# A change to a kernel

A Trainium2 kernel in raw Bass. Each change is traced through the code before it is run; then its result is given, and at the end why.

## The inputs

From the reference program:

~~~python
D_MODEL = 1024
BATCH = 1
SEQ = 256
DEPTH = 2
GRID_W = 64
CTX_LEN = 256
D_MIX = D_MODEL
GROUP_W = D_MIX // 4
GLA_HEADS = 4
GLA_DV = GROUP_W // GLA_HEADS
GLA_DK = GLA_DV // 2
GLA_QK_W = GLA_HEADS * GLA_DK
GLA_GATE_RANK = 16
GLA_GATE_NORM = 16.0
GLA_CHUNK = 64
CONF_WIDTH = 31
SC_WIDTH = 3
POOL_WINDOWS = (2, 4, 8, 16)
POOL_GROUPS = 4
POOL_GW = GROUP_W // POOL_GROUPS
N_GROUPS = 4
EXPERTS_PER_GROUP = 8
N_EXPERTS = N_GROUPS * EXPERTS_PER_GROUP
TOP_K_INNER = 2
D_EXPERT = D_MODEL // 2
MOE_BLOCK = 256
NORM_EPS = 1e-6
IN_SPLITS = (GLA_QK_W, GLA_QK_W, GROUP_W, GROUP_W, GLA_GATE_RANK, GLA_GATE_RANK,
             2 * GROUP_W, GROUP_W, GROUP_W, GROUP_W, GROUP_W)
N_IN = 2 * GLA_QK_W + 2 * GLA_GATE_RANK + 8 * GROUP_W
kernel_name = 'hybrid_parallel_group_flow_block'
_drawn_inputs = setup_inputs
def setup_inputs(seed: int = 0) -> dict:
    key = jax.random.key(seed)
    keys = iter(jax.random.split(key, 32))
    def rnd(shape, scale):
        return jax.random.normal(next(keys), shape, jnp.float32) * scale
    L, D = DEPTH, D_MODEL
    return {
        'x': rnd((BATCH, SEQ, D), 1.0),
        'c': rnd((BATCH, D), 1.0),
        'ctx': rnd((BATCH, CTX_LEN, D), 1.0),
        'c_ctx': rnd((D,), 1.0),
        'w_mod': rnd((L, D, 6 * D), 0.5 * D ** -0.5),
        'b_mod': rnd((L, 6 * D), 0.02),
        'g_norm1': 1.0 + rnd((L, D), 0.05),
        'g_norm2': 1.0 + rnd((L, D), 0.05),
        'w_in': rnd((L, D, N_IN), D ** -0.5),
        'gla_w_gate_f': rnd((L, GLA_GATE_RANK, GLA_QK_W), GLA_GATE_RANK ** -0.5),
        'gla_b_gate_f': rnd((L, GLA_QK_W), 0.1),
        'gla_w_gate_b': rnd((L, GLA_GATE_RANK, GLA_QK_W), GLA_GATE_RANK ** -0.5),
        'gla_b_gate_b': rnd((L, GLA_QK_W), 0.1),
        'gla_g_out': 1.0 + rnd((L, GROUP_W), 0.05),
        'conf_w_dw': rnd((L, CONF_WIDTH, GROUP_W), CONF_WIDTH ** -0.5),
        'conf_b_dw': rnd((L, GROUP_W), 0.02),
        'conf_ln_g': 1.0 + rnd((L, GROUP_W), 0.05),
        'conf_ln_b': rnd((L, GROUP_W), 0.02),
        'sc_w_dw': rnd((L, SC_WIDTH, GROUP_W), SC_WIDTH ** -0.5),
        'pool_w': rnd((L, POOL_GROUPS, POOL_GW, POOL_GW), POOL_GW ** -0.5),
        'pool_scale': 1.0 + rnd((L, GROUP_W), 0.1),
        'w_out': rnd((L, D_MIX, D), D_MIX ** -0.5),
        'router_w_group': rnd((L, D, N_GROUPS), D ** -0.5),
        'router_b_group': rnd((L, N_GROUPS), 0.01),
        'router_w_expert': rnd((L, D, N_EXPERTS), D ** -0.5),
        'router_b_expert': rnd((L, N_EXPERTS), 0.01),
        'expert_w_in': rnd((L, N_EXPERTS, D, 2 * D_EXPERT), D ** -0.5),
        'expert_w_out': rnd((L, N_EXPERTS, D_EXPERT, D), D_EXPERT ** -0.5),
        'g_final': 1.0 + rnd((D,), 0.05),
    }
def setup_inputs(seed=0):
    import zlib
    import numpy as np
    out = dict(_drawn_inputs(seed))
    spreads = {}
    factors = {'c_ctx': 2.983,
     'gla_w_gate_f': 2.752,
     'gla_b_gate_f': 5.475,
     'gla_w_gate_b': 3.403,
     'gla_b_gate_b': 8.0,
     'gla_g_out': 5.184,
     'conf_b_dw': 5.134,
     'conf_ln_g': 5.796,
     'conf_ln_b': 21.34,
     'router_b_group': 14.404,
     'router_b_expert': 21.91,
     'pool_scale': 3.177}
    for name, (base, spread) in spreads.items():
        noise = np.random.default_rng([zlib.crc32(name.encode()), seed]).standard_normal(out[name].shape)
        drawn = base * np.exp(spread * noise) if base else spread * noise
        out[name] = jnp.asarray(drawn.astype(out[name].dtype))
    for name, factor in factors.items():
        out[name] = (out[name] * factor).astype(out[name].dtype)
    return out
~~~

## The kernel

This version passes the check below. Parts that the changes do not touch are left out, as marked.

~~~python
import numpy as np
from contextlib import ExitStack
import concourse.bass as bass
from concourse import mybir
ALU = mybir.AluOpType
ACT = mybir.ActivationFunctionType
F32 = mybir.dt.float32
BF16 = mybir.dt.bfloat16
I32 = mybir.dt.int32
U32 = mybir.dt.uint32
AX_X = mybir.AxisListType.X
P = 128
D = 1024
KT = D // P
DEPTH = 2
SEQ = 256
CTX = 256
XT_TILES = SEQ // P
TILES = (SEQ + CTX) // P
GRID_W = 64
ROWS = SEQ // GRID_W
# ... lines 22 to 34 left out
NG = 4
# ... lines 36 to 41 left out
QTR = D // 4
MAX_BLOCKS = 64
# ... lines 44 to 50 left out
WIN = [(C_CONF, C_SC), (C_SC, C_XP), (C_XP, N_IN), (C_Q, C_G), (C_G, C_CONF)]
PADW = 8
# ... lines 53 to 63 stand in the diff
    if name == "w_out":
        return a.reshape(DEPTH, 2, 4, P, D)[:, ::-1].transpose(0, 1, 3, 2, 4).reshape(DEPTH, 2, P, 4 * D)
    if name == "expert_w_out":
        return a.reshape(DEPTH, NE, 4, P, D).transpose(0, 1, 3, 2, 4).reshape(DEPTH, NE, P, 4 * D)
# ... lines 68 to 71 left out
def _const_layout():
    at = 0
    for name, n in (("ident", P), ("ones", P), ("before", P), ("sel", 2), ("heads", HEADS), ("pair", 2), ("eps", 1), ("chunks", 2),
                    ("tok1", TILES), ("qrow", 1), ("rev4", NG), ("rev32", NE), ("thr", 2 * 16), ("expert", 1),
                    ("slot", P), ("block", MAX_BLOCKS), ("key", DEPTH),
# ... lines 77 to 115 left out
    key = np.tile(np.arange(P, dtype=np.float32)[:, None], (1, DEPTH))
# ... lines 117 to 119 left out
        for n, (e, at) in enumerate(FIXED[l].items()):
# ... lines 121 to 130 left out
    for g, win in enumerate(WINDOWS):
# ... lines 132 to 137 left out
def gla_steps(l):
    nt = layer_tiles(l)
    last = nt - 1
# ... lines 141 to 160 left out
def turned_jobs(name, i):
    return [((name, i, 0), "D"), ((name, i, 1), "D")]
def half_jobs(half):
    return [(("norm", 1, half, j), "AD"[j % 2]) for j in range(KT // 2)]
def scan_jobs(l, opened):
    readers = {"mod": "A", "next": "A", "o": "AD", "ty": "A", "out": "D", "pre": "D"}
    jobs = []
    for name, *args in gla_steps(l):
        if name == "scores":
            jobs += [(("score", args[0], 0), "D"), (("score", args[0], 1), "D")]
        elif name in ("modT", "nextT"):
# ... lines 172 to 174 left out
        elif name in ("rms", "modu"):
# ... lines 176 to 178 left out
        elif name != "pre" and not (name == "out" and opened):
            jobs.append(((name, *args), readers[name]))
    return jobs
def psum_jobs(l, opened=False):
    nt = layer_tiles(l)
    jobs = []
    norms = [(("norm", 0, k), "AD"[k % 2]) for k in range(KT)]
    gated = [(("cgate", 0), "A"), (("ca", 0), "D"), (("cgate", 1), "A"), (("ca", 1), "D")]
    if l == 0:
        quarters = [[(("mod", q), "A"), (("modT", q), "D")] for q in range(4)]
# ... lines 189 to 195 left out
    jobs += [(("scx", 0), "D"), (("scx", 1), "D"), (("pool", 0), "A"), (("pool", 1), "A")]
    jobs += [(("z",), "A")]
# ... lines 198 to 207 stand in the diff
    jobs += scan_jobs(l, opened)
    more = l + 1 < DEPTH
# ... lines 210 to 212 left out
    jobs += [(("next", 3), "A")] * more + [(("first", 0), ""), (("first", 1), "")]
    jobs += [(k, "") for k, _ in turned_jobs("nextT", 1)] * more + [(("lists",), "D"), (("tables",), "D")]
    return [((l,) + k, c) for k, c in jobs]
BANK_OF = {("blocks",): 1, ("next", 3): 2, ("first", 0): 4, ("first", 1): 5, ("nextT", 1, 0): 6, ("nextT", 1, 1): 7,
           ("lists",): 2,           ("tables",): 3}
class PsumJobs:
    def __init__(self, jobs):
        self.keys = [k for k, _ in jobs]
        self.readers = [c for _, c in jobs]
        self.at = {k: i for i, k in enumerate(self.keys)}
# ... lines 223 to 225 left out
        for c in self.readers:
            for x in c:
                n[x] += 1
            self.upto.append(dict(n))
        self.last = {}
        self.where = {}
        self.next = 0
    def lay_out(self, order):
        held = {b: -1 for b in range(8)}
        for key in order:
            i = self.at[key]
            b = BANK_OF.get(key[1:], min(held, key=held.get))
            self.where[key], self.last[key] = b, held[b]
            held[b] = i
class Ring:
    def __init__(self):
        self.count = [0] * 12
        self.where = {}
    def add(self, key, slot):
# ... lines 245 to 261 stand in the diff
ALWAYS = 4
WRITTEN_OUT = 9
# ... lines 264 to 272 left out
def build(nc, t_in, out):
    ctx = ExitStack()
    with ctx:
        def sb(name, shape, dt=F32):
            return ctx.enter_context(nc.sbuf_tensor(name, shape, dt))
        def sem(name):
            return ctx.enter_context(nc.semaphore(name))
        SLOT = 4 * D
        ring = sb("ring", [P, 6 * SLOT])
        X = sb("resid", [P, TILES, D])
        gates = sb("gates", [P, 2, D])
# ... lines 284 to 301 left out
        modv = sb("modv", [P, 2, 2, 2, KT])
        msb = sb("msb", [P, 1024])
        egate = sb("egate", [P, 2, QTR])
        gvec = sb("gvec", [P, 2, 2, KT])
# ... lines 306 to 314 left out
        banks = ctx.enter_context(nc.psum_tensor("bank", [P, 8, 512], F32))
# ... lines 316 to 331 left out
        slot = [ring[:, s * SLOT:(s + 1) * SLOT] for s in range(6)] + [states[:, :], work[:, 6144 - SLOT:], actT[:, :],
# ... lines 333 to 356 left out
        S = states[:, :].rearrange("p (i c n) -> p i c n", i=2, c=NCH)
# ... lines 358 to 364 left out
        ye = [work[:, 1280:1536], msb[:, 768:1024]]
        sel = work[:, 1536:2048]
        raw = msb[:, 0:256]
        xeT = msb[:, 256:512].rearrange("p (i n) -> p i n", i=2)
        sil = msb[:, 512:640].rearrange("p (i n) -> p i n", i=2)
        hT = msb[:, 640:768].rearrange("p (i n) -> p i n", i=2)
        gfin = gates[:, 1, :]
# ... lines 372 to 377 left out
        sm = Small()
        ss = sm(TILES)
        rstd = sm(TILES)
        sso = sm(TILES * HEADS)
# ... lines 382 to 388 stand in the diff
        pos = sm(2 * TILES).rearrange("p (j t) -> p j t", j=2)
        cnt = sm(17)
        ahead_of = sm(2)
        order_key = sm(1)
        blk = sm(2 * TILES).rearrange("p (j t) -> p j t", j=2)
        place = sm(2 * TILES).rearrange("p (j t) -> p j t", j=2)
# ... lines 395 to 406 left out
        first = work[:, 2048:2304].rearrange("p (t s) -> p t s", t=TILES)
# ... lines 408 to 410 left out
        made, read_a, read_d = sem("made"), sem("read_a"), sem("read_d")
        slot_ready = [sem(f"slot_ready{s}") for s in range(10)] + [sem("slot_in_parts_ready"), sem("second_slot_in_parts_ready")]
# ... lines 413 to 429 left out
        s_gvec = sem("gate_columns_ready")
# ... lines 431 to 463 left out
        b_gath = [[sem(f"b_gathered{l}_{b}") for b in range(2)] for l in range(DEPTH)]
        s_xg = sem("s_first_blocks_on_chip")
# ... lines 466 to 471 stand in the diff
        s_out = sem("stored")
        jobs = PsumJobs([j for l in range(DEPTH) for j in psum_jobs(l)])
        jobs.lay_out([k for l in range(DEPTH) for k, _ in psum_jobs(l, opened=True)])
        chunks = Ring()
        for l in range(DEPTH):
            for key, at in zip(stream(l), stream_slots(l)):
                chunks.add(key, at)
            for e in range(NE):
                for c in range(3):
                    chunks.add((l, "expert", e, c), chunk_slot(l, e, c))
        N_PAR = 21
        LAYER_T = [layer_tiles(l) for l in range(DEPTH)]
        def take(eng, l, *key):
            i = jobs.at[(l,) + key]
            eng.wait_ge(made, i + 1)
            return PS[jobs.where[(l,) + key]]
        def done(ins, who, l, *key):
            i = jobs.at[(l,) + key]
            jobs.taken[who].append(i)
            assert jobs.taken[who] == sorted(jobs.taken[who]) and jobs.upto[i][who] == len(jobs.taken[who]), key
            return ins.then_inc(read_a if who == "A" else read_d, 1)
        def got(eng, who, l, *key):
            eng.wait_ge(read_a if who == "A" else read_d, jobs.upto[jobs.at[(l,) + key]][who])
        def last_use(key):
            l, name, n = key
            if name == "mod":
                return key if key in jobs.at else (l - 1, "next", n)
# ... lines 499 to 504 stand in the diff
        wout = t_in["w_out"]
        def win(l, n):
            a, b = [P * KT * sum(v - u for u, v in WIN[0:i]) for i in (n, n + 1)]
            return t_in["w_in"][l, a:b].rearrange("(p k n) -> p k n", p=P, k=KT)
        ewin = t_in["expert_w_in"].rearrange("l e (p h k) n -> (l e) h p (k n)", h=2, k=4)
        ewout = t_in["expert_w_out"].rearrange("l e p (k n) -> (l e) p k n", k=4)
        def slot_view(key):
            s, _ = chunks.where[key]
            v = slot[s]
            if key[1] == "mod":
                return v.rearrange("p (k n) -> p k n", k=KT)
            if key[1] == "win":
# ... lines 517 to 520 left out
        def state_in(d, c):
            n = ORDER[d].index(c)
            return S[:, d, ORDER[d][n - 1], :] if n else S0
        def route(dve, link, tt, ts, stt, quarter, first_tokens, l, nt):
# ... lines 525 to 590 left out
            tt(first[:, 0:nt, :], mine[0][:, 0:nt, :], mine[1][:, 0:nt, :], ALU.add).then_inc(s_first, 1)
# ... lines 592 to 623 left out
                done(dve.tensor_copy(xtab[0:1, 0:3 * PLACES + 1], bank[0:1, 0:3 * PLACES + 1]), "D", l, "lists")
# ... lines 625 to 627 left out
                done(dve.tensor_copy(xrow[0:1, 0:3 * PLACES + 2], bank[0:1, 0:3 * PLACES + 2]), "D", l, "lists")
# ... lines 629 to 656 left out
        def blocks_of(eng, at):
            n = eng.value_load(xtab[0:1, bass.ds(at + PLACES, 1)], min_val=1, max_val=SEQ * 2 // BLK)
            first = eng.value_load(xtab[0:1, bass.ds(at, 1)], min_val=0, max_val=MAX_BLOCKS)
# ... lines 660 to 664 left out
        def load_modulation(eng, l):
            b = t_in["b_mod"][l].rearrange("(i p k) -> p i k", p=P, k=KT)
            eng.dma_start(bmod[:, :, :], b).then_inc(s_mpar[l], 16)
            eng.dma_start(gnorm[:, :], t_in["g_norm2"][l].rearrange("(p k) -> p k", k=KT)).then_inc(s_mpar[l], 16)
# ... lines 669 to 698 left out
        def _(sp):
            sp.dma_start(craw[:, 0, :], t_in["c"][0].rearrange("(p k) -> p k", k=KT)).then_inc(s_c, 16)
            sp.dma_start(craw[:, 1, :], t_in["c_ctx"].rearrange("(p k) -> p k", k=KT)).then_inc(s_c, 16)
            sp.dma_start(X[:, 0:XT_TILES, :], t_in["x"][0].rearrange("(t p) d -> p t d", p=P)).then_inc(s_in[0], 16)
            sp.dma_start(X[:, XT_TILES:, :], t_in["ctx"][0].rearrange("(t p) d -> p t d", p=P)).then_inc(s_in[1], 16)
            for l in range(DEPTH):
                def half_chunk(s, h):
# ... lines 706 to 711 left out
                    sp.dma_start(halves(s)[h], src).then_inc(slot_ready[s], 16)
                for local, key in enumerate(stream(l)):
                    s, _ = chunks.where[key]
                    n = key[2]
                    if local >= (2 if l else 6):
# ... lines 717 to 724 stand in the diff
                            of_30 = blocks_before(sp, NE - 1)
                        if s == 2:
                            sp.wait_ge(b_out[l - 1], of_29 + 0)
                        else:
                            sp.wait_ge(b_hid[l - 1], (of_29 if s < 2 else of_30) + 0)
                        sp.sem_inc(s_paced, 1)
                    dst = slot_view(key)
                    if key[1] == "mod":
                        src = wmod[key[0], n].rearrange("p (k n) -> p k n", k=KT)
                    elif key[1] == "win":
                        src = win(l, n)
                    else:
                        src = wout[l, n].rearrange("p (k n) -> p k n", k=4)
                    if key == (0, "win", 0):
# ... lines 739 to 747 stand in the diff
                        if l:
                            sp.wait_ge(s_xn, norm_base(l, 0) + TILES)
                            half_chunk(10, 0)
                    if key == (0, "mod", 1):
                        dst, src = first_win
                        sp.dma_start(dst[:, 4:, :], src[:, 4:, :]).then_inc(s_win0, 16)
                def expert_chunk(e, c, s):
                    if c == 2:
                        src = ewout[bass.ds(e + NE * l, 1), :, :, :].rearrange("o p k n -> (o p) k n")
                        dst = slot[s].rearrange("p (k n) -> p k n", k=4)
                    else:
                        src = ewin[bass.ds(e + NE * l, 1), c, :, :].rearrange("o p n -> (o p) n")
                        dst = slot[s]
                    sp.dma_start(dst, src).then_inc(slot_ready[s], 16)
# ... lines 762 to 765 left out
                for e, c in ahead:
                    s = expert_slot(e, c)
                    key = [k for k in stream(l) if chunks.where[k][0] == s][-1] if s < 4 else None
                    if s == 5 or key == (l, "wout", 0):
                        sp.wait_ge(s_pre, l + 1)
                    elif s < 4:
                        sp.wait_ge(made, jobs.at[last_use(key)] + 1)
                    elif s == 4:
                        sp.wait_ge(made, jobs.at[(l, "o", LAYER_T[l] - 1)] + 1)
                    elif s == 8:
                        sp.wait_ge(made, jobs.at[(l, "htok", LAYER_T[l] - 1, 1)] + 1)
                    elif s == 6:
                        sp.wait_ge(s_hd, 16 * sum(LAYER_T[:l + 1]))
                        sp.wait_ge(made, jobs.at[(l, "first", 1)] + 1)
                    else:
                        sp.wait_ge(made, jobs.at[(l, "tables")] + 1)
                        sp.wait_ge(s_tab, l + 1)
                    expert_chunk(e, c, s)
                    if l + 1 == DEPTH and s == 8:
                        sp.wait_ge(s_res, sum(LAYER_T))
# ... lines 786 to 789 left out
                def refill(at, j):
# ... lines 791 to 793 left out
                    for c in range(3):
                        if isinstance(at, int) and (at, c) in HELD[l]:
                            continue
                        sp.wait_ge((b_scA, b_hid, b_out)[c][l], gone + 0)
                        sp.sem_inc(s_paced, 1)
                        expert_chunk(e, c, chunk_slot(l, j, c))
                sp.wait_ge(s_xt, l + 1)
# ... lines 801 to 806 left out
                else:
# ... lines 808 to 812 left out
                    sp.dma_start(gfin, t_in["g_final"].rearrange("(o d) -> o d", o=1).broadcast_to([P, D])).then_inc(s_gf, 16)
            for t in range(XT_TILES):
                sp.wait_ge(s_fin, t + 1)
                sp.dma_start(out[0, t * P:(t + 1) * P, :], X[:, t, :]).then_inc(s_out, 16)
            sp.wait_ge(s_out, 16 * XT_TILES)
        @block.gpsimd
        def _(pool):
            steps = [0]
            def link(ins):
                steps[0] += 1
                ins.then_inc(s_pool, 1)
                pool.wait_ge(s_pool, steps[0])
# ... lines 825 to 828 left out
            for l in range(DEPTH):
                nt = LAYER_T[l]
                vs = 2 if l < DEPTH - 1 else 1
                def store_gates(i):
                    g = i // 5
                    pool.wait_ge(s_gvec, 2 * l + g + 1)
# ... lines 835 to 842 stand in the diff
                    pool.wait_ge(s_gs, 16 * (2 * l + 2))
                    row = 4 * l + 2
# ... lines 845 to 851 left out
                if l == 0:
                    s, landed = chunks.where[(0, "mod", 1)]
                    pool.wait_ge(slot_ready[s], landed)
# ... lines 855 to 860 stand in the diff
                    a, b, src = pA, pB, pin[:, m, :]
                    if l == m == 0:
# ... lines 863 to 904 left out
                pool.wait_ge(s_res, sum(LAYER_T[:l + 1]))
# ... lines 906 to 929 left out
                pool.wait_ge(s_hd, 16 * sum(LAYER_T[:l + 1]))
# ... lines 931 to 942 left out
                pool.sem_inc(s_gend, 1)
                if l + 1 < DEPTH:
# ... lines 945 to 950 stand in the diff
            def link(ins):
                steps[0] += 1
                ins.then_inc(s_act, 1)
                act.wait_ge(s_act, steps[0])
            def copy(o, i, func=ACT.Copy, **kw):
                return act.activation(o, i, func, **kw)
            act.dma_start(cst[:, 0:INV], t_in["consts"][:, 0:INV]).then_inc(s_cst, 16)
            for l in range(DEPTH):
                r = 3 * KT * l
                act.dma_start(bg_rows[r:r + 2 * KT, :],
                              t_in["b_mod"][l, 0:2 * D].rearrange("(r p) -> r p", p=P)).then_inc(s_bg, 16)
                act.dma_start(bg_rows[r + 2 * KT:r + 3 * KT, :],
                              t_in["g_norm1"][l].rearrange("(r p) -> r p", p=P)).then_inc(s_bg, 16)
            act.wait_ge(s_setup, 1)
            act.wait_ge(s_c, 32)
            for v in range(2):
                act.activation(csil[:, :, v], craw[:, v, :], ACT.Silu).then_inc(s_csil, 1)
# ... lines 968 to 970 left out
            def mod_rows(l, n):
                bank = take(act, l, "mod", n)
                rows = msb[:, :].rearrange("p (k q) -> p k q", k=KT)[:, :, 64 * (n % 2):64 * (n % 2 + 1)]
                done(copy(rows, bank[:, :].rearrange("p (q k) -> p k q", k=KT)), "A", l, "mod", n)
# ... lines 975 to 977 left out
            def root_of_squares(l, n, t):
                if n == 1:
                    act.wait_ge(s_res, sum(LAYER_T[:l]) + t + 1)
                elif l and t < LAYER_T[l - 1]:
                    act.wait_ge(s_comb, sum(LAYER_T[:l - 1]) + t + 1)
# ... lines 983 to 985 left out
                copy(rstd[:, t:t + 1], ss[:, t:t + 1], ACT.Sqrt, bias=const("eps"), scale=1.0 / D).then_inc(s_ss, 1)
# ... lines 987 to 1014 left out
            for l in range(DEPTH):
# ... lines 1016 to 1022 left out
                if l == 0:
# ... lines 1024 to 1026 left out
                    for q in range(4):
                        if q:
                            quarter_rows(0, q, "mod")
                        got(act, "A", 0, "norm", 0, 2 * q)
                        act.wait_ge(s_quarter, q + 1)
                        for v in range(2):
                            part = aT[:, 2 * q, 256 * v:256 * v + 256]
                            ins = copy(part, part, ACT.Identity, bias=modv[:, 0, 0, v, 2 * q:2 * q + 1],
                                       scale=modv[:, 0, 1, v, 2 * q:2 * q + 1])
# ... lines 1036 to 1039 left out
                for m in range(2):
                    bank = take(act, l, "cgate", m)
                    done(copy(sg[:, m, 0:N], bank[:, 0:N], ACT.Sigmoid), "A", l, "cgate", m)
                for m in range(2):
                    bank = take(act, l, "scb", m)
                    done(copy(scb[:, m, 0:N], bank[:, 0:N]), "A", l, "scb", m)
# ... lines 1046 to 1051 stand in the diff
                    ins = copy(pin[:, m, 0:POOL_X].rearrange("p (r w) -> p r w", r=ROWS)[:, :, PADW:PADW + GRID_W],
                               bank[:, 0:SEQ].rearrange("p (r w) -> p r w", r=ROWS))
                    if nt == TILES:
                        ins = copy(pin[:, m, POOL_X + PADW:POOL_X + PADW + CTX], bank[:, SEQ:SEQ + CTX])
                    done(ins, "A", l, "pool", m)
                bank = take(act, l, "z")
                for t in range(TILES):
                    ins = copy(zT[0:2 * RANK, t * P:(t + 1) * P], bank[2 * RANK * t:2 * RANK * (t + 1), 0:P])
                done(ins, "A", l, "z")
                for i in range(2):
                    bank = take(act, l, "zw", i)
                    o = lab[:, :, 2 * i:2 * i + 2, :].rearrange("p d t c -> p t d c")
                    ins = copy(o, bank[:, :].rearrange("p (t d c) -> p t d c", t=2, d=2), ACT.Abs)
# ... lines 1065 to 1067 left out
                link(copy(flat, flat, ACT.Exp, scale=-1.0))
                copy(flat, flat, ACT.Ln, bias=1.0).then_inc(s_lab, 1)
                got(act, "D", l, "mean")
                copy(sg[:, :, 0:N], glu[:, :, 0:N], ACT.Square).then_inc(s_sq, 1)
                for t in range(nt):
                    bank = take(act, l, "g", t)
# ... lines 1074 to 1081 stand in the diff
                        ins = copy(ex[:, j, :, :].rearrange("p t c -> p (t c)"), bank[:, :], ACT.Exp,
                                   scale=s / GATE_NORM)
                    done(ins, "A", l, "cum", i)
                bank = take(act, l, "dec")
                ins = copy(dec, bank[:, 0:2 * NCH].rearrange("p (i c) -> p i c", i=2), ACT.Exp, scale=1 / GATE_NORM)
                done(ins, "A", l, "dec")
                for t in range(TILES):
# ... lines 1089 to 1097 stand in the diff
                            copy(glu[:, m, 0:N], glu[:, m, 0:N], ACT.Silu, bias=chv[:, m, V_LB:V_LB + 1],
                                 scale=chv[:, m, V_LG:V_LG + 1]).then_inc(s_yc, 1)
                for d in range(2):
                    bank = take(act, l, "tq", d)
                    done(copy(qdT[:, d, :], bank[:, :]), "A", l, "tq", d)
                    bank = take(act, l, "tk", d)
                    done(copy(kiT[:, d, :], bank[:, :]), "A", l, "tk", d)
                def rows_T(t):
                    bank = take(act, l, "ty", t)
                    ins = copy(aT[:, 0:2, t * P:(t + 1) * P], bank[:, 0:256].rearrange("p (m n) -> p m n", m=2))
                    done(ins, "A", l, "ty", t)
                def squares(t):
                    bank = take(act, l, "o", t)
                    sq = ex[:, t % 2, 0:2, :].rearrange("p t c -> p (t c)")
                    if t >= 2:
                        act.wait_ge(s_y, sum(LAYER_T[:l]) + t - 1)
                    done(copy(sq, bank[:, 0:256], ACT.Square), "A", l, "o", t)
                    act.wait_ge(s_so, n_y + t + 1)
                    so = sso[:, HEADS * t:HEADS * (t + 1)]
                    copy(so, so, ACT.Sqrt, bias=const("eps"), scale=1.0 / DV).then_inc(s_ro, 1)
# ... lines 1118 to 1127 left out
                for g in range(2):
                    rows = slice(64 * g, 64 * g + NE + NG)
# ... lines 1130 to 1141 left out
                copy(r4[1][:, 0:nt, :], r4[0][:, 0:nt, :], ACT.Exp).then_inc(s_eg, 1)
                act.wait_ge(s_ddh, 2 * l + 2)
                copy(rr[3][:, 0:nt], rr[2][:, 0:nt], ACT.Exp).then_inc(s_eg, 1)
# ... lines 1145 to 1147 left out
                for b in range(2):
                    bank = take(act, l, "first", b)
                    copy(xg[:, b, :], bank[:, 0:QTR]).then_inc(s_xg, 1)
# ... lines 1151 to 1153 left out
                with act.Fori(0, count) as k:
                    act.wait_ge(b_hid[l], k + 1)
                    copy(raw, PS[1][:, 0:256]).then_inc(b_raw[l], 1)
                    act.wait_ge(b_t2[l], k + 1)
                    gate_T = PS[2][:, 0:256].rearrange("p (i n) -> p i n", i=2)[:, :, 0:2 * BLK]
                    copy(sil, gate_T, ACT.Silu).then_inc(b_sil[l], 1)
# ... lines 1160 to 1162 left out
        def _(pe):
# ... lines 1164 to 1179 left out
            def chunk(l, *key):
                s, v = chunks.where[(l,) + key]
                pe.wait_ge(slot_ready[s], v)
# ... lines 1183 to 1188 left out
            def mod_product(l, n, name="mod"):
                w = chunk(l + (name == "next"), "mod", n)
                bank = open_(l, name, n)
                for k in range(KT):
                    g = 32 * (k % 4)
                    ins = mm(bank[g:g + 32, :], csil[:, k, :], w[:, k, :], start=k < 4, stop=k >= 4)
                ins.then_inc(made, 1)
            def mod_T(l, i, name="mod"):
                got(pe, "A", l, name, 2 * i + 1)
                for h in range(2):
                    bank = open_(l, name + "T", i, h)
                    for k in range(4):
                        ins = tr(bank[:, k * P:(k + 1) * P], msb[:, (4 * h + k) * P:(4 * h + k + 1) * P], ident)
                    ins.then_inc(made, 1)
# ... lines 1203 to 1240 left out
            for l in range(DEPTH):
# ... lines 1242 to 1351 left out
                pe.wait_ge(s_sq, l + 1)
                bank = open_(l, "var")
# ... lines 1354 to 1361 stand in the diff
                    mm(bank[:, :], const(name), la[:, i // 2, :, :].rearrange("p t c -> p (t c)"), start=True,
                       stop=True).then_inc(made, 1)
                bank = open_(l, "dec")
                for d in range(2):
                    for t in range(TILES):
# ... lines 1367 to 1380 stand in the diff
                        ins = mm(bank[:, a:512], aT[:, k, t * P:(t + 1) * P], w[:, k, a:512], start=k == 0,
                                 stop=k == KT - 1)
# ... lines 1383 to 1386 left out
                    for m in range(2):
                        bank = open_(l, "pm", m)
                        rows = pin[:, m, 0:POOL_X].rearrange("p (r w) -> p r w", r=ROWS)[:, :, PADW:PADW + GRID_W]
                        ins = mm(bank[:, 0:SEQ], poolw[:, m, :], rows, start=True, stop=True)
# ... lines 1391 to 1394 left out
                mod_product(l, 8)
                mod_product(l, 9)
                for d in range(2):
                    if d:
                        mod_T(l, 4)
# ... lines 1400 to 1591 left out
                def expert(e, j, landed):
                    s0, s1, s2 = [chunk_slot(l, j, c) for c in range(3)]
                    n, first = blocks_of(pe, e)
                    with pe.Fori(0, n) as b:
                        k = first + b
                        pe.wait_ge(b_xeT[l], k + 1)
                        pe.wait_ge(slot_ready[s0], landed[0])
# ... lines 1599 to 1604 left out
                        pe.wait_ge(slot_ready[s1], landed[1])
# ... lines 1606 to 1614 left out
                        pe.wait_ge(slot_ready[s2], landed[2])
# ... lines 1616 to 1636 left out
                else:
# ... lines 1638 to 1641 left out
                    pe.wait_ge(s_comb, sum(LAYER_T[:l + 1]))
                pe.wait_ge(b_xeT[l], count + 1)
        @block.vector
        def _(dve):
# ... lines 1646 to 1650 left out
            def link(ins):
                dve.wait_ge(s_dve, step(ins))
# ... lines 1653 to 1664 left out
            def quarter(l, q, at, *key):
                half = mt[:, :, 4 * (q % 2):4 * (q % 2) + 4]
                rows = take(dve, at, *key)[:, :].rearrange("p (j g c) -> p c j g", j=4, g=4)[:, 0:2, :, :]
                ins = dve.tensor_reduce(half, rows, AX_X, ALU.add)
# ... lines 1669 to 1674 left out
                link(tt(modv[:, 0, :, :, ks], half.rearrange("p v (i k) -> p i v k", i=2),
                        bc(first_bg[:, l, 0:2, ks], 2, 2), ALU.add))
# ... lines 1677 to 1694 stand in the diff
                        ALU.mult).then_inc(s_modv, 1)
            def modulate(l):
                for k in range(1, KT, 2):
                    bank = take(dve, l, "norm", 0, k)
                    for v in range(2):
                        c = slice(256 * v, 256 * v + 256)
                        ins = ts(aT[:, k, c], bank[:, c], modv[:, 0, 1, v, k:k + 1], modv[:, 0, 0, v, k:k + 1],
                                 ALU.mult, ALU.add)
                    done(ins, "D", l, "norm", 0, k)
            def modulate_half(l, half):
# ... lines 1705 to 1707 left out
                for j in range(1, KT // 2, 2):
                    bank = take(dve, l, "norm", 1, half, j)
                    for i in range(2):
                        k = 2 * j + i
                        ins = ts(aT[:, k, W * half:W * (half + 1)], bank[:, W * i:W * (i + 1)],
                                 modv[:, 1, 1, v, k:k + 1], modv[:, 1, 0, v, k:k + 1], ALU.mult, ALU.add)
                    done(ins, "D", l, "norm", 1, half, j)
            def taps(dst, src, m, row, width, both, bias):
                c = width // 2
                def part(kind):
# ... lines 1718 to 1739 left out
            def run_chains(chains):
                last = [0] * len(chains)
                live = list(range(len(chains)))
                while live:
                    for i in list(live):
# ... lines 1745 to 1748 left out
                        if last[i]:
                            dve.wait_ge(s_dve, last[i])
                        last[i] = step(f())
                dve.wait_ge(s_dve, steps[0])
            for l in range(DEPTH):
# ... lines 1754 to 1766 left out
                if l == 0:
# ... lines 1768 to 1771 left out
                    for q in range(4):
                        quarter(0, q, 0, "modT", q)
                        for v in range(2):
                            k = 2 * q + 1
                            part = aT[:, k, 256 * v:256 * v + 256]
# ... lines 1777 to 1804 left out
                for m in range(2):
                    chains += taps(sca, scp, m, V_SC, SC_K, nt == TILES, None)
# ... lines 1807 to 1812 stand in the diff
                    for d in range(2):
                        z = bank[:, :].rearrange("p (t d c) -> p d t c", t=2, d=2)[:, d, :, :]
                        ins = stt(la[:, d, 2 * i:2 * i + 2, :], z, 0.0, lab[:, d, 2 * i:2 * i + 2, :], ALU.min,
                                  ALU.subtract)
                    done(ins, "D", l, "zw", i)
                bank = take(dve, l, "mean")
# ... lines 1819 to 1824 stand in the diff
                for m in range(2):
                    ins = tt(glu[:, m, 0:N], glu[:, m, 0:N], r, ALU.mult)
                ins.then_inc(s_un, 1)
# ... lines 1828 to 1837 stand in the diff
                    got(dve, "A", l, "cum", 2 * d + 1)
                    q = qkvg[:, :, 0:QK_W]
# ... lines 1840 to 1846 left out
                got(dve, "A", l, "dec")
# ... lines 1848 to 1874 left out
                def rows(t):
# ... lines 1876 to 1884 left out
                    dve.tensor_reduce(so, sq, AX_X, ALU.add).then_inc(s_so, 1)
# ... lines 1886 to 1944 left out
                for t in range(nt):
# ... lines 1946 to 1948 left out
                    part = banks[:, a:a + 4, QTR * (t % XT_TILES):QTR * (t % XT_TILES + 1)]
                    v = X[:, t, :].rearrange("p (g n) -> p g n", g=4)
                    tt(v, part, v, ALU.add).then_inc(s_comb, 1)
# ... lines 1952 to 1978 left out
~~~

## The check

Each version is built for the chip and then run in the instruction-level simulator with its race detector on. The run must end, and the outputs must be finite and agree with the reference within bounds. A version can fail by a data race, a semaphore race, a deadlock, NaN or inf, wrong values, a read of memory that it has not written, or a refusal by the build. The simulator fills memory that was never written with NaN and refuses most reads of bytes that still belong to an earlier tile.

## Change 1, to the kernel above

~~~diff
--- before.py
+++ after.py
@@ -53,11 +53,14 @@
 PX = GRID_W + 2 * PADW
 POOL_X = ROWS * PX
 POOL_N = POOL_X + CTX + 2 * PADW
+BY_ROWS = [(4, 7, 5, 6), (4, 5, 6, 7)]
 def in_chunks(name, a):
     if name == "w_mod":
         first = a[:, :, 0:2 * D].reshape(DEPTH, P, KT, 2, 4, 256).transpose(0, 4, 1, 2, 3, 5)
         rest = a[:, :, 2 * D:].reshape(DEPTH, P, KT, 8, 512).transpose(0, 3, 1, 2, 4)
-        return np.concatenate([first.reshape(DEPTH, 4, P, -1), rest.reshape(DEPTH, 8, P, -1)], axis=1)
+        rest = rest.reshape(DEPTH, 8, P, -1)
+        rest[:, 0:4] = a[:, :, 2 * D:4 * D].reshape(DEPTH, D, 2, P, 2, 4).transpose(0, 2, 4, 3, 5, 1).reshape(DEPTH, 4, P, -1)
+        return np.concatenate([first.reshape(DEPTH, 4, P, -1), rest], axis=1)
     if name == "w_in":
         rows = a.reshape(DEPTH, KT, P, N_IN).transpose(0, 2, 1, 3)
         return np.concatenate([rows[:, :, :, u:v].reshape(DEPTH, -1) for u, v in WIN], axis=1)
@@ -198,10 +201,9 @@
     jobs += [(("zw", 0), "AD"), (("zw", 1), "AD"), (("mean",), "D")]
     jobs += [(("g", t), "A") for t in range(nt)]
     jobs += [(("var",), "A")]
-    jobs += [(("mod", 4), "A"), (("mod", 5), "A")]
-    jobs += [(("cum", i), "A") for i in range(4)] + [(("dec",), "A")] + turned_jobs("modT", 2)
+    jobs += [(("cum", i), "A") for i in range(4)] + [(("dec",), "A")]
     jobs += [(("qkv", 0), "A"), (("pm", 0), "D"), (("pm", 1), "D"), (("qkv", 1), "A")]
-    jobs += [(("mod", 6), "A"), (("mod", 7), "A"), (("qkv", 2), "A")] + turned_jobs("modT", 3) + [(("qkv", 3), "A")]
+    jobs += [(("qkv", 2), "A"), (("qkv", 3), "A")]
     jobs += [(("mod", 8), "A"), (("mod", 9), "A")]
     jobs += [(("tq", 0), "A"), (("tk", 0), "A")] + turned_jobs("modT", 4) + [(("tq", 1), "A"), (("tk", 1), "A")]
     jobs += [(("kv", t, par), "D") for t in (2, 3, 0, 1) for par in range(2)]
@@ -245,17 +247,19 @@
         self.count[slot] += 32 if slot >= 10 else 16
         self.where[key] = (slot, self.count[slot])
 def stream(l):
-    keys = [(l, "win", n) for n in (0, 1, 2, 4, 3)] + [(l, "mod", 4), (l, "mod", 5)]
+    keys = [(l, "win", n) for n in (0, 1, 2, 4, 3)]
     if l == 0:
         keys = [(0, "mod", 0)] + keys[0:1] + [(0, "mod", n) for n in (1, 2, 3)] + keys[1:]
-    keys += [(l, "wout", 0)] * (l == 0) + [(l, "mod", 6), (l, "mod", 7)] + [(l, "wout", 0)] * (l > 0)
-    keys += [(l, "mod", 8), (l, "mod", 9), (l, "wout", 1), (l, "mod", 10), (l, "mod", 11)]
+        keys += [(0, "mod", n) for n in (7, 4, 5, 6)] + [(0, "wout", 0), (0, "mod", 9), (0, "mod", 8)]
+    else:
+        keys += [(l, "mod", n) for n in (4, 5, 6, 7)] + [(l, "wout", 0), (l, "mod", 8), (l, "mod", 9)]
+    keys += [(l, "wout", 1), (l, "mod", 10), (l, "mod", 11)]
     if l + 1 < DEPTH:
         keys += [(l + 1, "mod", n) for n in range(4)]
     return keys
 def stream_slots(l):
     slots = [3, 0, 2, 1, 3, 1, 2, 3, 0] if l == 0 else [0, 1, 2, 3, 0]
-    slots += ([1, 2, 3, 1, 2, 1, 2] if l == 0 else [1, 2, 1, 3, 2, 1, 3])
+    slots += ([9, 1, 2, 1, 3, 2, 1] if l == 0 else [1, 2, 1, 3, 2, 1, 3])
     return slots + ([1, 0, 2] + [0, 2, 0, 2] if l + 1 < DEPTH else [1, 0, 3])
 GROUPS = [(0, 1, 2), (3, 4, 5), (8, 6, 7)]
 HELD = [{(NE - 1, 0): 9}, {(3, 0): 9, (3, 1): 10, (3, 2): 11}]
@@ -382,7 +386,7 @@
         ro = sm(TILES * HEADS)
         warm = sm(1)
         dec = sm(2 * NCH).rearrange("p (i c) -> p i c", i=2)
-        mt = sm(2 * KT).rearrange("p (v k) -> p v k", v=2)
+        mt, mt3 = [sm(2 * KT).rearrange("p (v k) -> p v k", v=2) for _ in range(2)]
         r4 = [sm(TILES * NG).rearrange("p (t n) -> p t n", t=TILES) for _ in range(4)]
         rr = [sm(TILES) for _ in range(8)]
         wt = sm(2 * TILES).rearrange("p (j t) -> p j t", j=2)
@@ -466,6 +470,9 @@
         s_gend = sem("gathers_over")
         s_mark = sem("pool_goes_on")
         s_paced = sem("stream_goes_on")
+        s_crow = sem("conditions_in_each_row_loaded")
+        s_silrow = sem("silu_c_in_each_row")
+        s_byrow = sem("modulation_chunk_summed_by_rows")
         s_comb = sem("combined")
         s_gf = sem("final_gain_loaded")
         s_fin = sem("final_rows")
@@ -499,6 +506,8 @@
             if name == "wout":
                 return (l, "out", LAYER_T[l] - 1, 1)
             return ((l, "ca", 1), (l, "scc", 1), (l, "pool", 1), (l, "qkv", TILES - 1), (l, "g", LAYER_T[l] - 1))[n]
+        def summed(l, n):
+            return sum(len(b) for b in BY_ROWS[:l]) + BY_ROWS[l].index(n) + 1
         def norm_base(l, n):
             return sum(TILES + LAYER_T[i] for i in range(l)) + TILES * n
         wmod = t_in["w_mod"]
@@ -717,8 +726,13 @@
                         sp.wait_ge(slot_ready[chunks.where[stream(l)[local - 2]][0]],
                                    chunks.where[stream(l)[local - 2]][1])
                     if local >= 4:
-                        before = max(i for i in range(local) if stream_slots(l)[i] == s)
-                        sp.wait_ge(made, jobs.at[last_use(stream(l)[before])] + 1)
+                        before = max((i for i in range(local) if stream_slots(l)[i] == s), default=None)
+                        if before is not None:
+                            freed_by = stream(l)[before]
+                            if freed_by[1] == "mod" and freed_by[2] in BY_ROWS[l]:
+                                sp.wait_ge(s_byrow, summed(l, freed_by[2]))
+                            else:
+                                sp.wait_ge(made, jobs.at[last_use(freed_by)] + 1)
                     elif l:
                         if local == 0:
                             of_29 = blocks_before(sp, NE - 2)
@@ -739,9 +753,11 @@
                         first_win = dst, src
                         dst, src = dst[:, 0:4, :], src[:, 0:4, :]
                     sp.dma_start(dst, src).then_inc(slot_ready[s], 16)
-                    if key == (l, "win", 3):
+                    if key == ((l, "win", 3) if l else (0, "wout", 0)):
                         if l:
                             sp.wait_ge(made, jobs.at[(l, "vec")] + 1)
+                        else:
+                            sp.wait_ge(s_byrow, summed(0, 7))
                         e, c = [k for k, v in HELD[l].items() if v == 9][0]
                         held_src = ewin[e + NE * l:e + NE * l + 1, c, :, :].rearrange("o p n -> (o p) n")
                         sp.dma_start(held[:, :], held_src).then_inc(slot_ready[9], 16)
@@ -835,8 +851,15 @@
                     row = 2 * (2 * l + g)
                     pool.dma_start(gd[row:row + 2, :].rearrange("v (p k) -> p v k", k=KT),
                                    gvec[:, g, :, :]).then_inc(s_gs, 16)
+                def load_conditions(l):
+                    rows = [(l, t_in["c"][0])]
+                    if l == 0:
+                        rows.append((1, t_in["c_ctx"]))
+                    for v, c in rows:
+                        pool.dma_start(gates[:, v, :], c.rearrange("(o d) -> o d", o=1).broadcast_to([P, D])).then_inc(s_crow, 16)
                 def load_gates():
                     pool.wait_ge(s_gs, 16 * (2 * l + 1))
+                    pool.wait_ge(s_byrow, summed(l, BY_ROWS[l][-1]))
                     row = 4 * l
                     pool.dma_start(gates[:, 0:vs, :], bc(gd[row:row + vs, :], 0, P)).then_inc(s_gb, 16)
                 def load_expert_gates():
@@ -855,6 +878,7 @@
                     pool.wait_ge(s_setup, 6)
                     load_params(pool, 0)
                     pool.dma_start(cst[:, INV:CONST_N], t_in["consts"][:, INV:]).then_inc(s_inv, 16)
+                    load_conditions(0)
                 n = POOL_N if nt == TILES else POOL_X
                 for m in range(2):
                     got(pool, "A", l, "pool", m)
@@ -945,6 +969,7 @@
                     got(pool, "D", l, "routerT")
                     load_modulation(pool, l + 1)
                     load_params(pool, l + 1)
+                    load_conditions(l + 1)
         @block.scalar
         def _(act):
             steps = [0]
@@ -1046,6 +1071,9 @@
                 for m in range(2):
                     bank = take(act, l, "scc", m)
                     done(copy(scc[:, m, 0:N], bank[:, 0:N]), "A", l, "scc", m)
+                act.wait_ge(s_crow, 16 * (l + 2))
+                c_rows = gates[:, l:2, :]
+                copy(c_rows, c_rows, ACT.Silu).then_inc(s_silrow, 1)
                 act.wait_ge(s_setup, 4 + 2 * (l + 1))
                 for m in range(2):
                     bank = take(act, l, "pool", m)
@@ -1074,8 +1102,6 @@
                     done(copy(qkvg[:, t, 512:768], bank[:, 0:256], ACT.Silu), "A", l, "g", t)
                 bank = take(act, l, "var")
                 done(copy(u[:, 0, 0:N], bank[:, 0:N], ACT.Sqrt, bias=const("eps"), scale=1.0 / GROUP_W), "A", l, "var")
-                mod_rows(l, 4)
-                mod_rows(l, 5)
                 for i, outs in enumerate((((0, 1.0), (1, -1.0)), ((2, 1.0),), ((3, 1.0), (4, -1.0)), ((5, 1.0),))):
                     bank = take(act, l, "cum", i)
                     for j, s in outs:
@@ -1089,9 +1115,10 @@
                     bank = take(act, l, "qkv", t)
                     a = 0 if t < nt else QK_W
                     done(copy(qkvg[:, t, a:512], bank[:, a:512]), "A", l, "qkv", t)
-                    if t in (1, 3):
-                        mod_rows(l, 2 * t + 4 - t // 3 * 2)
-                        mod_rows(l, 2 * t + 5 - t // 3 * 2)
+                    if t == TILES - 1:
+                        act.wait_ge(s_byrow, summed(l, BY_ROWS[l][-1]))
+                        mod_rows(l, 8)
+                        mod_rows(l, 9)
                     if t == 0:
                         act.wait_ge(s_un, l + 1)
                         for m in range(2):
@@ -1354,8 +1381,6 @@
                 for m in range(2):
                     ins = mm(bank[:, 0:N], ones, sg[:, m, 0:N], start=m == 0, stop=m == 1)
                 ins.then_inc(made, 1)
-                mod_product(l, 4)
-                mod_product(l, 5)
                 got(pe, "D", l, "zw", 1)
                 for i, name in enumerate(("cum_f", "after", "cum_b", "prev")):
                     bank = open_(l, "cum", i)
@@ -1367,14 +1392,8 @@
                         a = 2 * (TILES * d + t)
                         ins = mm(bank[:, a:a + 2], la[:, d, t, :], const("chunks"), start=True, stop=True)
                 ins.then_inc(made, 1)
-                mod_T(l, 2)
                 w = chunk(l, "win", 3)
                 for t in range(TILES):
-                    if t == 2:
-                        mod_product(l, 6)
-                        mod_product(l, 7)
-                    elif t == 3:
-                        mod_T(l, 3)
                     bank = open_(l, "qkv", t)
                     a = 0 if t < nt else QK_W
                     for k in range(KT):
@@ -1677,18 +1696,37 @@
                 stt(modv[:, 0, 1, :, ks], modv[:, 0, 1, :, ks], 1.0, bc(first_bg[:, l, 2, ks], 1, 2), ALU.add,
                     ALU.mult).then_inc(s_quarter, 1)
                 dve.wait_ge(s_quarter, 4 * l + q + 1)
+            def sum_by_rows(l, n, v, last=True):
+                s, ready = chunks.where[(l, "mod", n)]
+                dve.wait_ge(slot_ready[s], ready)
+                dve.wait_ge(s_silrow, l + 1)
+                sums = mt if n < 6 else mt3
+                for j in range(4):
+                    at = 4 * (n % 2) + j
+                    part = slot[s][:, D * j:D * (j + 1)]
+                    ins = dve.tensor_tensor_reduce(part if last else msb[:, :], part, gates[:, max(v, l), :],
+                                                   1.0, 0.0, ALU.mult, ALU.add, sums[:, v, at:at + 1])
+                    if not last:
+                        link(ins)
+                if last:
+                    ins.then_inc(s_byrow, 1)
             def shift_scale(l, i):
-                for h in range(2):
-                    bank = take(dve, l, "modT", i, h)
-                    rows = bank[:, :].rearrange("p (k g c) -> p c k g", k=4, g=4)[:, 0:2, :, :]
-                    done(dve.tensor_reduce(mt[:, :, 4 * h:4 * h + 4], rows, AX_X, ALU.add), "D", l, "modT", i, h)
-                got(dve, "D", l, "modT", i, 1)
+                sums = mt
+                if i in (2, 3):
+                    sums = mt if i == 2 else mt3
+                    dve.wait_ge(s_byrow, max(summed(l, 2 * i), summed(l, 2 * i + 1)))
+                else:
+                    for h in range(2):
+                        bank = take(dve, l, "modT", i, h)
+                        rows = bank[:, :].rearrange("p (k g c) -> p c k g", k=4, g=4)[:, 0:2, :, :]
+                        done(dve.tensor_reduce(mt[:, :, 4 * h:4 * h + 4], rows, AX_X, ALU.add), "D", l, "modT", i, h)
+                    got(dve, "D", l, "modT", i, 1)
                 b = bc(bmod[:, i, :], 1, 2)
                 if i in (2, 5):
-                    tt(gvec[:, i // 5, :, :], mt, b, ALU.add).then_inc(s_gvec, 1)
+                    tt(gvec[:, i // 5, :, :], sums, b, ALU.add).then_inc(s_gvec, 1)
                     dve.wait_ge(s_gvec, 2 * l + i // 5 + 1)
                 elif i == 3:
-                    link(tt(modv[:, 1, 0, :, :], mt, b, ALU.add))
+                    link(tt(modv[:, 1, 0, :, :], sums, b, ALU.add))
                 else:
                     link(tt(mt, mt, b, ALU.add))
                     stt(modv[:, 1, 1, :, :], mt, 1.0, bc(gnorm[:, :], 1, 2), ALU.add,
@@ -1807,6 +1845,12 @@
                 run_chains(chains)
                 for m in range(2):
                     tt(sca[:, m, 0:N], sca[:, m, 0:N], scb[:, m, 0:N], ALU.mult)
+                if l == 0:
+                    sum_by_rows(l, 4, 0, False)
+                    sum_by_rows(l, 4, 1)
+                    sum_by_rows(l, 7, 0, False)
+                else:
+                    sum_by_rows(l, 4, 0)
                 dve.wait_ge(s_lab, l + 1)
                 for i in range(2):
                     bank = take(dve, l, "zw", i)
@@ -1819,6 +1863,12 @@
                 for m in range(2):
                     ins = stt(glu[:, m, 0:N], bank[:, 0:N], -1.0 / GROUP_W, u[:, m, 0:N], ALU.mult, ALU.add)
                 done(ins, "D", l, "mean")
+                if l == 0:
+                    sum_by_rows(l, 7, 1)
+                    sum_by_rows(l, 5, 0, False)
+                    sum_by_rows(l, 5, 1)
+                else:
+                    sum_by_rows(l, 5, 0)
                 got(dve, "A", l, "var")
                 r = u[:, 0, 0:N]
                 link(dve.reciprocal(r, r))
@@ -1828,10 +1878,17 @@
                 dve.wait_ge(s_un, l + 1)
                 dve.wait_ge(s_mpar[l], 16 * 2)
                 shift_scale(l, 2)
+                if l == 0:
+                    sum_by_rows(l, 6, 0, False)
+                    sum_by_rows(l, 6, 1)
+                else:
+                    sum_by_rows(l, 6, 0)
                 for m in range(2):
                     bank = take(dve, l, "pm", m)
                     done(ts(u[:, m, 0:N], bank[:, 0:N], chv[:, m, V_PS:V_PS + 1], None, ALU.mult),
                          "D", l, "pm", m)
+                if l:
+                    sum_by_rows(l, 7, 0)
                 shift_scale(l, 3)
                 got(dve, "A", l, "qkv", TILES - 1)
                 for d in range(2):
~~~

### Trace

1. Hunks in order.
- `BY_ROWS`, `in_chunks`: chunks 4 to 7 of `w_mod` are laid out transposed.
- `psum_jobs`: drops `mod` 4 to 7, `modT` 2 and 3.
- `stream`, `stream_slots`: new layer-0 order, mod 7 in slot 9.
- `mt3`: 16 more small words.
- Semaphores `s_crow`, `s_silrow`, `s_byrow`; helper `summed`.
- SP: slot-free waits on `s_byrow`; the layer-0 `held` load moves behind `wout` 0.
- Pool: `load_conditions` writes `gates`; `load_gates` waits on `s_byrow`.
- ACT: Silu in place on `gates[:, l:2, :]`; `mod_rows` 4 to 7 removed; a wait before `mod_rows(l, 8)`.
- PE: `mod_product` 4 to 7 and `mod_T` 2, 3 removed.
- DVE: `sum_by_rows` touches slots, `msb`, `gates`, `mt`, `mt3`; `shift_scale` 2 and 3 read those sums.

2. Layout. The reshape `(DEPTH, D, 2, P, 2, 4)` splits a column as i·1024 + p·8 + h·4 + j, and the transpose gives (l, i, h, p, j, d). Chunk n = 4 + 2i + h holds 4·1024 words per partition, which equals `SLOT`. `part = slot[s][:, D*j:D*(j+1)]` is column p·8 + 4h + j over all d, and `at = 4 * (n % 2) + j` equals 4h + j. Does that match the bias? `bmod` is read as `(i p k) -> p i k`, column p·8 + k. The rows of `gates` hold c in natural d order, as does the d axis. The indices agree.

3. Stream. Layer 0 has 9 + 7 + 3 + 4 = 23 keys and 23 slots: mod7→9, mod4→1, mod5→2, mod6→1, wout0→3, mod9→2, mod8→1, wout1→1. DVE's `last` calls run 4, 7, 5, 6, so `s_byrow` reads 1, 2, 3, 4, matching `BY_ROWS[0]`. SP waits: mod6 on `summed(0,4)` = 1, mod9 on 3, mod8 on 4, wout1 on `made` of `mod` 8, a job that remains. Layer 1 runs 4, 5, 6, 7 for values 5 to 8: mod6 (slot 1) waits 5, wout0 (slot 2) waits 6, mod8 (slot 1) waits 7, mod9 (slot 3) waits 8. Only the fourth reduce increments. The Trainium skill, "PSUM — Partial Sum Buffer", states that VectorE's queue is strict FIFO and that an engine-attached increment fires on completion, which puts the three earlier reduces ahead of it. No removed job is still named by `last_use`, because the `BY_ROWS` branch catches chunks 4 to 7.

4. Slot 9. mod7 has `before` = None and lands at 16; mod7 is the first printed access to that slot. DVE waits `slot_ready[9] >= 16`. Can the `held` load overwrite it early, or fill the count? It is issued after `sp.wait_ge(s_byrow, summed(0, 7))` = 2, which follows DVE's wait and its last access. `Ring.add` now gives the held expert chunk 32 in place of 16. The lines that form `landed` are left out.

5. `gates`, layer 0. Two DMAs bring `s_crow` to 32, and ACT waits `16 * (l + 2)` = 32, the full count of both. Silu covers rows 0:2 and sets `s_silrow` = 1, which `sum_by_rows` awaits. `load_gates` overwrites rows 0:2 only after `s_byrow` ≥ 4, the last reader.

6. `gates`, layer 1. `load_conditions(1)` has `rows = [(1, c)]`: 32 + 16 = 48, equal to ACT's wait. The reduce reads `gates[:, max(0, 1), :]`, row 1, which holds silu(c). Can the load hit layer 0's context gate while DVE still reads it? It follows `got(pool, "D", l, "routerT")`, a DVE job at the routing stage, past the residual update. `load_gates` writes row 0 only (`vs` = 1). `gfin` is also row 1: SP issues that load after its wait for `s_byrow` ≥ 8 at mod9, so the reduces are over by then.

7. `msb` as scratch. In layer 0 DVE writes all 1024 columns in the non-last calls, each under `link`, so write after write is ordered, and the later in-place pass on `part` follows completed reads. Earlier reader: PE's transposes for `modT` q, which DVE has taken through `quarter(0, q, 0, "modT", q)` up to q = 3. Next writer: `mod_rows(l, 8)`, behind `act.wait_ge(s_byrow, …)` = 4. Layer 1 makes only `last` calls and leaves `msb` alone. Aliases in lines 333 to 364 are left out.

8. `mt`, `mt3`. Layer 0 writes v = 0, 1 and columns 0 to 7 of each. `shift_scale(0, 2)` waits max(1, 3) = 3, `shift_scale(0, 3)` waits max(4, 2) = 4; layer 1 waits 6 and 8. These waits close the same-engine read after write that the Trainium skill, "VectorE: DVE Perf Modes", warns of. Layer 1 writes v = 0 only. Is v = 1 unwritten when read? `mt[:, 1]` was filled by `quarter`, `mt3[:, 1]` in layer 0, so both are finite, and the layer-1 gate load takes one row. The earlier read of `mt` in `quarter` is under `link`, and the read in `shift_scale(l, 2)` is awaited through `s_gvec`.

9. Deadlock search. `sum_by_rows(0, 4, 0)` needs mod4, which needs `made` at `scc` 1 and win3 landed (freed by `ca` 1); both jobs lie before this DVE point. It needs `s_silrow`: ACT is past `scc`, and the pool issues the loads before its pooling loop. mod5 needs `pool` 1 made. mod6 needs value 1. SP then holds at `g`, which PE makes without any sum. PE's `mod_product(l, 8)` needs value 4; DVE reaches sum 6 after `var` and `s_un`, neither of which depends on it. ACT's wait at t = 3 comes after its `var` and `qkv` 0 to 3 reads. In layer 1 value 8 follows the `pm` reads, which PE makes after `qkv` 0, and mod7's slot needs only `g`. The call site of `load_gates` relative to the pooling is left out. No cycle forms in the printed lines.

10. Removed blocks and their waits. Eight jobs leave each layer, and each is removed on PE, ACT and DVE alike, so the `done` assertions still count in order. `lay_out` recomputes banks and previous holders. PE loses `got(pe, "A", l, "mod", 5)` and 7, which guarded reads of `msb` that are gone too. DVE loses `take` of `modT` 2 and 3; its next write to `u` follows `take(dve, l, "pm", m)`, and its reads of `qkvg` follow `got(dve, "A", l, "qkv", TILES - 1)`.

11. Legality. The reduce has two fp32 SBUF inputs starting at partition 0 and a [128, 1] fp32 accumulator output. On the signature of `tensor_tensor_reduce` the Trainium skill does not say. The condition loads are plain copies whose source repeats, which the skill's "DMA: Bandwidth & Descriptors" allows. Growth is 64 bytes and three semaphores; the capacity of `Small` is left out.

12. Weighing. No printed line gives a certain fault. The riskiest new access is the `held` load over mod7 in slot 9, closed by `sp.wait_ge(s_byrow, summed(0, 7))`. Next is the overwrite of `gates`, closed by the new wait in `load_gates`. The open points are unprinted, among them `landed`, the aliases, `Small`, the call site of `load_gates`, and the builder's handling of the reduce. The forecast is a pass.

Verdict before the run: it passes the check (chance of passing: 64 in 100).

### Result

The version passed the check. It also gave the right result on a Trainium2 chip.

## Why change 1 passed

A near version failed with a data race:

~~~text
RaceCondition: Single-core race (core 0)
WRITE(msb) without proper synchronization with prior op WRITE(msb) which is DVE instruction #153, but this WRITE is only synchronized with DVE instructions through #150.
Prior Instruction I-5645 : DVE TENSOR_TENSOR_REDUCE wait:S[silu_c_in_each_row]>=1 out=[dt.float32@msb_set:[[1024, 128], [1, 1024]], dt.float32@small_set+57:[[240, 128], [1, 1]]] in=[dt.float32@ring_set+4096:[[24576, 128], [1, 1024]], dt.float32@gates_set:[[2048, 128], [1, 1024]], 0, 1] isa_opcode=174 verify=True op_name=TENSOR_TENSOR_REDUCE rd1_en=True subdim=0 shape=CustomDveShape.TTSS imm2=0.0 row=1 perf_max=0 stateful=False 
[cut]
~~~

From that version to this one:

~~~diff
--- before.py
+++ after.py
@@ -1704,6 +1704,9 @@
                 for j in range(4):
                     at = 4 * (n % 2) + j
-                    ins = dve.tensor_tensor_reduce(msb[:, :], slot[s][:, D * j:D * (j + 1)], gates[:, max(v, l), :],
+                    part = slot[s][:, D * j:D * (j + 1)]
+                    ins = dve.tensor_tensor_reduce(part if last else msb[:, :], part, gates[:, max(v, l), :],
                                                    1.0, 0.0, ALU.mult, ALU.add, sums[:, v, at:at + 1])
+                    if not last:
+                        link(ins)
                 if last:
                     ins.then_inc(s_byrow, 1)
~~~

In layer 0 each chunk is reduced twice, for v = 0 and v = 1, so the first pass must keep the weights and needs a scratch output. That scratch is the most fragile access. The near version sent every reduce to `msb[:, :]`, all 1024 columns, with no wait inside `for j in range(4)`. Its message names two writes of `msb`. The prior one, I-5645, waits on `silu_c_in_each_row` >= 1 and reads `ring_set+4096`, which is slot 1 (1 × `SLOT`, j = 0): the first reduce of `sum_by_rows(l, 4, 0, False)`. The second write is cut; it is likely the j = 1 reduce.

The deciding rule is behind the message: two DVE writes of the same bytes need a semaphore wait that covers the first, or an explicit drain between them, and queue order does not count. Here `if not last: link(ins)` waits for each scratch write to complete, and `part if last else msb[:, :]` sends last passes to four disjoint quarters of the slot.

The Trainium skill, "VectorE: DVE Perf Modes", measures stale data for a same-engine read after write. The near version on a chip: not run. Nothing printed reads the scratch products.

The trace in hindsight. Step 7 decided it: "each under `link`, so write after write is ordered" names the line the near version lacked. The pass settles, for the simulator's checks, the open doubts on `landed` for slot 9 (step 4), the aliases of `msb` (step 7), the call site of `load_gates` (step 9), and the reduce's signature and the capacity of `Small` (step 11); the chip run also gave the right result. Apart from the signature, those points rested on left-out lines, as did step 6's placing of `routerT` after the residual update. Step 12 ranked the `held` load riskiest and omitted the `msb` scratch, where the near version failed.

To carry over. When a change makes consecutive VectorE instructions dump an unwanted output into one scratch buffer, check that each write waits on the previous one's semaphore, has an explicit drain before it, or goes to disjoint bytes; the race detector flagged the unlinked form.
